# A change to a kernel

A Trainium2 kernel in raw Bass. Each change is traced through the code before it is run; then its result is given, and at the end why.

## The inputs

From the reference program:

~~~python
D_MODEL = 2048
BATCH = 1
SEQ = 256
DEPTH = 2
MEM_TOKENS = 256
EPS = 1e-6
ROPE_THETA = 10000.0
Q_BLOCK = 128
MLA_HEADS = D_MODEL // 256
QK_NOPE_DIM = 128
QK_ROPE_DIM = 64
QK_HEAD_DIM = QK_NOPE_DIM + QK_ROPE_DIM
V_HEAD_DIM = 128
Q_LORA_RANK = D_MODEL // 4
KV_LORA_RANK = D_MODEL // 8
MLA_WIDTH = MLA_HEADS * V_HEAD_DIM
CONV_WIDTH = D_MODEL // 4
CONV_K = 3
MEM_HEADS = 4
MEM_HEAD_DIM = D_MODEL // 16
MEM_WIDTH = MEM_HEADS * MEM_HEAD_DIM
MIX_WIDTH = MLA_WIDTH + CONV_WIDTH + MEM_WIDTH
IN_SPLITS = (Q_LORA_RANK, KV_LORA_RANK, QK_ROPE_DIM, CONV_WIDTH, CONV_WIDTH, CONV_WIDTH, MEM_WIDTH, MIX_WIDTH)
IN_COLS = Q_LORA_RANK + KV_LORA_RANK + QK_ROPE_DIM + 3 * CONV_WIDTH + MEM_WIDTH + MIX_WIDTH
DEPTH_2 = 1
GRID_W = 64
CTX_LEN = 256
N_MIXERS = 3
N_MOD = 6
MLP_HIDDEN = 4 * D_MODEL
NORM_EPS = 1e-6
FNET_GROUPS = 8
FNET_GROUP_DIM = D_MODEL // FNET_GROUPS
HGRN_EXPAND = 128
HGRN_HEADS = D_MODEL // HGRN_EXPAND
HGRN_DK = HGRN_EXPAND
HGRN_CHUNK = 16
def setup_inputs(seed=0):
    out = dict(first_inputs(seed))
    for name, value in second_inputs(seed + 1).items():
        if name != "x":
            out[name + "_2"] = value
    return out
def setup_inputs(seed=0):
    import zlib
    import numpy as np
    out = dict(_drawn_inputs(seed))
    spreads = {}
    factors = {'q_norm_g': 8.0, 'kv_norm_g': 8.0, 'mem_norm_g': 8.0, 'b_mod_2': 6.4, 'norm_g_2': 4.31}
    for name, (base, spread) in spreads.items():
        noise = np.random.default_rng([zlib.crc32(name.encode()), seed]).standard_normal(out[name].shape)
        drawn = base * np.exp(spread * noise) if base else spread * noise
        out[name] = __import__('jax').numpy.asarray(drawn.astype(out[name].dtype))
    for name, factor in factors.items():
        out[name] = (out[name] * factor).astype(out[name].dtype)
    return out
~~~

## The kernel

This version passes the check below. Parts that the changes do not touch are left out, as marked.

~~~python
from contextlib import ExitStack
import concourse.bass as bass
from concourse import mybir
F32 = mybir.dt.float32
F32R = mybir.dt.float32r
I32 = mybir.dt.int32
BF16 = mybir.dt.bfloat16
ALU = mybir.AluOpType
ACT = mybir.ActivationFunctionType
AX_X = mybir.AxisListType.X
P = 128
D = 2048
SEQ = 256
MT = SEQ // P
KT = D // P
DEPTH = 2
HEADS, NOPE, ROPE, VD = 8, 128, 64, 128
QHEAD = NOPE + ROPE
# ... lines 19 to 33 left out
UNITW = 2048
RAW = 4
HIR = 4
AHEAD = 3
# ... lines 38 to 45 left out
UNIT_AT = [sum(g[3] for g in GROUPS[:i]) for i in range(NG + 1)]
LU = UNIT_AT[-1]
LH = 2 * LU
H_AT = [2 * u for u in UNIT_AT]
# ... lines 50 to 53 left out
FN_H = DEPTH * LH
ML_H = FN_H + 32
END_H = ML_H + 4 * 64
# ... lines 57 to 64 left out
    return l * len(ACT_READS) + sum(r <= g for r in ACT_READS)
def dve_reads(l, g):
# ... lines 67 to 73 stand in the diff
def stage_end(step):
    return min(s + 8 for s in BY_TOKEN if step < s + 8)
GATE_PART = (2, 0, 1, 3)
QK_AT = [59 + 3 * h for h in range(HEADS)] + [84 + 3 * h for h in range(MH)]
NH = HEADS + MH
# ... lines 79 to 91 left out
MEM_HEAD = {f: LH - 10 + 2 * f for f in range(4)}
MOD_PASS = ((0, 4, 0), (2 * D, 2, 64), (3 * D, 4, 96), (5 * D, 2, 160))
MOD_UNITS = 192
MRING = 3
MOD_LEAD = 4
M3_BUSY = {q + PV_LAG for q in QK_AT}
# ... lines 98 to 103 stand in the diff
            if l == 0 and s in HEAVY_FIRST:
# ... lines 105 to 113 stand in the diff
                yield ML_H + 64 * q + s
def may_sum(step):
    if step < FN_H:
# ... lines 117 to 123 stand in the diff
    return max(c for c, p in enumerate(MOD_PASS) if p[2] <= j)
def mod_plan():
    units, sums, free = {}, {}, -1
    for step in mod_slots():
        if len(units) == MOD_UNITS or step <= free:
            continue
# ... lines 130 to 135 stand in the diff
    return units, sums
MOD_AT, MOD_SUM = mod_plan()
assert len(MOD_AT) == MOD_UNITS and len(MOD_SUM) == len(MOD_PASS)
MOD_END = {c: step for step, c in MOD_SUM.items()}
# ... lines 140 to 147 stand in the diff
INV_TURN = 0.15915494309189535
ROUNDER = 12582912.0
TURN_PARTS = (6.28125, 0.001934051513671875, 1.255422830581665e-06, 2.430840251310684e-10)
def half_of(step):
    if step >= FN_H:
        return 1024
    g = GROUPS[group_of(step % LH)]
    return g[2] * g[4] // 2
# ... lines 156 to 161 stand in the diff
        def at(name, shape, kb, dt=F32):
            return nc.alloc_sbuf_tensor_at(name, shape, dt, offset=origin + int(kb * 1024))
        def sem(name):
            return ctx.enter_context(nc.semaphore(name))
        H = at("H", [P, 2, KT, SEQ], 0, F32R)
        Y = at("Y", [P, 2, KT, SEQ], 32, F32R)
        Hhi, Hlo, Yhi, Ylo = H[:, 0], H[:, 1], Y[:, 0], Y[:, 1]
        raw = [at(f"raw{i}", [P, UNITW], 64 + 8 * i) for i in range(RAW)]
        wlo = [at(f"wlo{i}", [P, UNITW], 64 + 8 * i, F32R) for i in range(RAW)]
        whi = [at(f"whi{i}", [P, UNITW // 2], 96 + 4 * i, F32R) for i in range(HIR)]
        X = at("X", [P, MT, D], 112)
        A = 128
# ... lines 174 to 185 left out
        xn = at("xn", [P, MT, D], A + 12)
        csx = at("csx", [P, MT, 2 * SEQ], A + 36)
        otok = at("otok", [P, MT, D], A + 12)
# ... lines 189 to 208 left out
        msq = at("msq", [P, KT, SEQ], 32)
        memh = at("memh", [P, 8, SEQ], A + 28, F32R)
# ... lines 211 to 216 stand in the diff
        cross = at("cross", [P, CT, SEQ], A + 4)
        xhalf = [at(f"xhalf{i}", [P, 2, SEQ], 60 + 2 * i) for i in range(2)]
# ... lines 219 to 221 left out
        fin = at("fin", [P, MT, D], A + 36)
        warm = at("warm", [P, SEQ], A + 54, F32R)
# ... lines 224 to 230 stand in the diff
        sel = at("sel", [P, 8], m + 0.53125)
        gs = at("gs", [P, G_CONST], m + 0.5625)
# ... lines 233 to 241 left out
        sc = at("sc", [P, 96], m + 1.96875)
        SS, MS, RS = 0, 4, 8
        LS, LM, LR = 12, 16, 20
        NM, RSUM, RINV = 24, 28, 32
        OM, OR = 46, 48
        POW, EPSC, MX = 50, 52, 54
        PS, PN, XP, XN = 64, 5, 80, 3
        cvx = at("cvx", [P, 96], m + 2.34375)
        assert origin + (m + 2.71875) * 1024 <= nc.sbuf_top
        banks = ctx.enter_context(nc.psum_tensor("banks", [P, 8, 512], F32))
        flat_banks = banks.rearrange("p b n -> p (b n)")
        acc = [flat_banks[:, 1024 * i:1024 * (i + 1)] for i in range(2)]
        M = [banks[:, 4 + i, :] for i in range(4)]
        pair = [flat_banks[:, 1024 * i:1024 * (i + 1)] for i in range(4)]
        MODCOL = 480
        def bank(g):
            return banks[:, g, :]
        raw_in = [sem(f"raw_in{i}") for i in range(RAW)]
# ... lines 260 to 262 left out
        third_in, second_hi, second_lo, warm_set = map(sem, ("third_in", "second_hi", "second_lo", "warm_set"))
        hi_ready, lo_ready, half_used = sem("hi_ready"), sem("lo_ready"), sem("half_used")
        acc_act, acc_dve = sem("acc_act"), sem("acc_dve")
# ... lines 266 to 269 left out
        vec_in, rope_in, c_in, dft_in = map(sem, ("vec_in", "rope_in", "c_in", "dft_in"))
# ... lines 271 to 275 left out
        x_ss, x_rstd, x_xn, x_T, x_hi, x_lo = map(sem, ("x_ss", "x_rstd", "x_xn", "x_T", "x_hi", "x_lo"))
# ... lines 277 to 280 left out
        S_ready, mx_ready, nm_ready, exp_ready, inv_ready, P_ready, PT_done, PT_out, PV_done, o_out = map(sem, (
            "S_ready", "mx_ready", "nm_ready", "exp_ready", "inv_ready", "P_ready", "PT_done", "PT_out", "PV_done", "o_out"))
        g_tanh, y_val, y_hi, y_lo = map(sem, ("g_tanh", "y_val", "y_hi", "y_lo"))
        row_sq, o_ms, o_rstd, x_new, x_ms = map(sem, ("row_sq", "o_ms", "o_rstd", "x_new", "x_ms"))
        mod_in = [sem(f"mod_in{i}") for i in range(MRING)]
        mod_used, mod_T, mod_out = map(sem, ("mod_used", "mod_T", "mod_out"))
# ... lines 287 to 298 stand in the diff
        fin_step, stored = sem("fin_step"), sem("stored")
# ... lines 300 to 311 stand in the diff
            return (sems[1], k // 2 + 1) if k % 2 else (sems[0], k // 2 + 1)
        def weight_rows(w, k0, nk, c0, n):
            return w[k0 * P:(k0 + nk) * P, c0:c0 + n].rearrange("(k p) n -> p k n", p=P)
        def slot(u, nk, n):
            return raw[u % RAW][:, 0:nk * n].rearrange("p (k n) -> p k n", k=nk)
# ... lines 317 to 321 left out
        def split_hi(act, step):
            u, n = step // 2, half_of(step)
            arrived, n_in = loaded(step)
            act.wait_ge(arrived, n_in)
            if step >= HIR:
                act.wait_ge(half_used, free_after(step))
            nc.scalar.activation(hi_part(step, n), raw[u % RAW][:, (step % 2) * n:(step % 2) * n + n],
# ... lines 329 to 335 stand in the diff
        def mm(o, a, b, start, stop):
            return nc.tensor.matmul(o, a, b, start=start, stop=stop, skip_group_check=True)
        def halves(step, width, nk):
            n = nk * width
            hi = hi_part(step, n).rearrange("p (k n) -> p k n", n=width)
            lo = wlo[step // 2 % RAW][:, (step % 2) * n:(step % 2) * n + n].rearrange("p (k n) -> p k n", n=width)
            return hi, lo
        def fm_half(step, ps, act_in, cols, k0, nk, first, last, width, only=None):
# ... lines 344 to 353 left out
        def tm_half(step, ps, act_in, k0, nk, first, last, width, tokens=range(MT)):
            hi, lo = halves(step, width, nk)
            ah, al = act_in
            for kk in range(nk):
                k = k0 + kk
                for t in tokens:
                    o = ps[:, t * 512:t * 512 + width]
                    tok = slice(t * P, (t + 1) * P)
                    mm(o, ah[:, k, tok], hi[:, kk, :], first and kk == 0, False)
                    mm(o, ah[:, k, tok], lo[:, kk, :], False, False)
                    w = mm(o, al[:, k, tok], hi[:, kk, :], False, last and kk == nk - 1)
            return w
# ... lines 366 to 381 left out
        def pair_half(step, b0, k0, nk, first, last, only=None):
# ... lines 383 to 411 left out
            return ngs[:, i * KT:(i + 1) * KT]
        block = ctx.enter_context(nc.Block())
# ... lines 414 to 429 stand in the diff
                sp.dma_start(memx[:, 4 * b:4 * b + 4, :], memt[4 * b:4 * b + 4].rearrange("k p n -> p k n")).then_inc(mem_in[b], 16)
            for k in range(4):
                sp.dma_start(memx[:, k, :], memt[k]).then_inc(mem_in[0] if k == 3 else mem_first[k], 16)
                sp.dma_start(raw[0][:, 512 * k:512 * (k + 1)], w_mk[0][k * P:(k + 1) * P, 0:512]).then_inc(tile_loaded(k)[0], 16)
            for k in range(2):
                sp.dma_start(raw[1][:, 512 * k:512 * (k + 1)], w_mv[0][k * P:(k + 1) * P, 0:512]).then_inc(second_in[k], 16)
            sp.dma_start(raw[1][:, 1024:2048].rearrange("p (k n) -> p k n", k=2), weight_rows(w_mv[0], 2, 2, 0, 512)).then_inc(raw_in[1], 16)
            for l in range(DEPTH):
# ... lines 438 to 440 left out
                for g, (name, kind, width, units, nk) in enumerate(GROUPS):
                    for i in range(units):
                        at_unit = UNIT_AT[g] + i
# ... lines 444 to 467 left out
                        else:
                            w, c0 = src[name]
                            if name == "gate":
                                of = g - G_OF[name]
                                c0 = C_GATE + (2 * GATE_PART[of // 2] + of % 2 - of) * width
# ... lines 473 to 478 stand in the diff
                        if l + 1 < DEPTH:
                            sp.dma_start(gs[:, :], small[l + 1]).then_inc(small_in, 16)
                        else:
                            sp.dma_start(cs[:, :, :], dft.rearrange("(t p) n -> p t n", p=P)).then_inc(dft_in, 16)
                        sp.dma_start(post[:, :], post_g[l:l + 1, :].partition_broadcast(P)).then_inc(post_in, 16)
                    if g == G_OF["wo"] + 1 and l + 1 < DEPTH:
# ... lines 485 to 499 stand in the diff
                        u = ML_H // 2 + 32 * q + 4 * n + i
                        w = w_mlp_in[:, D * q:D * (q + 1)] if n < 4 else w_mlp_out[D * q:D * (q + 1), :]
                        load_unit(sp, u, slot(u, 4, 512), weight_rows(w, 4 * i, 4, 512 * (n % 4), 512))
                        load_mods(2 * u - MOD_LEAD)
            for i in range(len(LAST) * MT):
                sp.wait_ge(x_new, 10 + i + 1)
# ... lines 506 to 509 left out
        def _(pool):
# ... lines 511 to 517 left out
            def power(m0, r0, done, n=1):
                nc.gpsimd.tensor_tensor(sc[:, r0:r0 + n], sc[:, m0:m0 + n], sc[:, POW:POW + n], ALU.pow).then_inc(done, 1)
# ... lines 520 to 523 left out
            for l in range(DEPTH):
# ... lines 525 to 528 left out
                rstd(SS + 2, MS + 2, RS + 2, x_rstd)
                if l == 0:
                    pool.wait_ge(mem_ss, 1)
                    rstd(SS, MS, RS, mem_rstd)
# ... lines 533 to 545 stand in the diff
                nc.scalar.activation(junk[:, :], X[:, t, :], ACT.Square, scale=D ** -0.5,
                                     accum_out=sc[:, SS + 2 + t:SS + 3 + t]).then_inc(sq_step, 1)
# ... lines 548 to 552 left out
            def row_squares(tiles, n):
                for t in range(MT):
                    row_square(tiles[t], n, t)
            def x_squares(stage, t):
                for c in range(2):
                    act.wait_ge(x_new, 2 + 4 * stage + 2 * t + c + 1)
                    nc.scalar.activation(junk[:, 1024 * c:1024 * (c + 1)], X[:, t, 1024 * c:1024 * (c + 1)], ACT.Square, scale=D ** -0.5,
                                         accum_out=sc[:, XP + XN * t + c:XP + XN * t + c + 1]).then_inc(x_part, 1)
# ... lines 561 to 567 stand in the diff
                if l == 0:
# ... lines 569 to 573 left out
                nc.scalar.activation(memh[:, f % 8, :], mem_tile(l, f), ACT.Copy,
                                     scale=gs[:, KT + f:KT + f + 1]).then_inc(mem_hi, 1)
# ... lines 576 to 667 left out
            for l in range(DEPTH):
                base = l * LH
                for s in range(LH):
# ... lines 671 to 768 left out
                    for h in range(NH):
                        b = h % 2
                        if s == QK_AT[h] + 1:
                            act.wait_ge(inv_ready, l * NH + h + 1)
                            for t in range(MT):
                                w = nc.scalar.activation(prob[:, b, t, :], prob[:, b, t, :], ACT.Copy,
                                                         scale=sc[:, RINV + 2 * b + t:RINV + 2 * b + t + 1])
                            w.then_inc(P_ready, 1)
            for t in range(MT):
# ... lines 778 to 785 stand in the diff
                act.wait_ge(ab_ps, g + 1)
# ... lines 787 to 819 stand in the diff
                    act.wait_ge(x2_lo, p - 1)
                for f in (2 * p, 2 * p + 1):
                    nc.scalar.activation(vtmp[:, f % 4, :], x2_place(f), ACT.Identity, scale=A2[:, f:f + 1],
# ... lines 823 to 868 left out
        def _(dve):
            def tt(o, a, b, op):
                return nc.vector.tensor_tensor(o, a, b, op)
# ... lines 872 to 896 left out
            def token_residual(stage, t, a, gain):
                dve.wait_ge(row_sq, 2 * (4 * (DEPTH + stage) - 1) + t + 1)
                nc.vector.tensor_reduce(sc[:, OM + t:OM + t + 1], sc[:, PS + PN * t:PS + PN * t + PN], AX_X, ALU.add).then_inc(o_ms, 1)
                tt(otok[:, t, 1536:], a[:, t * 512:(t + 1) * 512], gain[:, 1536:], ALU.mult).then_inc(row_out, 1)
                dve.wait_ge(row_out, 2 * stage + t + 1)
                dve.wait_ge(o_rstd, DEPTH - 1 + 2 * stage + t + 1)
                for c in (slice(0, D // 2), slice(D // 2, D)):
                    nc.vector.scalar_tensor_tensor(X[:, t, c], otok[:, t, c], sc[:, OR + t:OR + t + 1], X[:, t, c],
                                                   ALU.mult, ALU.add).then_inc(x_new, 1)
            def token_norm(stage, t):
                dve.wait_ge(x_part, 4 * stage + 2 * t + 2)
                nc.vector.tensor_reduce(sc[:, MS + 2 + t:MS + 3 + t], sc[:, XP + XN * t:XP + XN * t + XN], AX_X, ALU.add).then_inc(x_ms, 1)
                dve.wait_ge(x_rstd, DEPTH + 2 * stage + t + 1)
# ... lines 910 to 916 left out
            def mod_unit(at_step):
                j = MOD_AT[at_step]
                c = pass_of(j)
                _, groups, j0 = MOD_PASS[c]
                dve.wait_ge(mod_in[j % MRING], 16 * (j // MRING + 1))
                co = (0 if groups == 4 else 64) + j - j0
                co = cvx[:, co:co + 1]
                if j == 0:
                    dve.wait_ge(cv_ready, 1)
                if j == j0:
                    if c:
                        dve.wait_ge(mod_T, c)
                    nc.vector.tensor_scalar(modacc[:, :], modw[j % MRING][:, :], co, None, ALU.mult).then_inc(mod_used, 1)
                else:
                    dve.wait_ge(mod_used, j)
                    nc.vector.scalar_tensor_tensor(modacc[:, :], modw[j % MRING][:, :], co, modacc[:, :],
                                                   ALU.mult, ALU.add).then_inc(mod_used, 1)
            def mod_added(at_step):
                if at_step - 1 in MOD_SUM:
                    c = MOD_SUM[at_step - 1]
                    col, groups, _ = MOD_PASS[c]
                    dve.wait_ge(mod_T, c + 1)
                    cols = modT[:, col // P:col // P + 8 * groups].rearrange("p (e t) -> p e t", e=groups)
                    tt(cols, M[3][:, MODCOL:MODCOL + 8 * groups].rearrange("p (t e) -> p e t", e=groups), cols, ALU.add).then_inc(mod_out, 1)
# ... lines 941 to 1050 left out
            for l in range(DEPTH):
                base = l * LH
                for s in range(LH):
# ... lines 1054 to 1164 left out
                    if l == DEPTH - 1 and s == GATE_ROW[0]:
                        dve.wait_ge(mod_out, 2)
                        tt(R[:, 0:KT], mod(2), ng(1), ALU.mult).then_inc(r_ready, 1)
                        nc.vector.scalar_tensor_tensor(A1[:, :], mod(1), 1.0, ng(0), ALU.add, ALU.mult)
                        nc.vector.tensor_scalar(S1[:, :], mod(0), float(SEQ), None, ALU.mult)
                    for i in range(8):
# ... lines 1171 to 1176 stand in the diff
                token_residual(0, t, acc[acc_of(NG - 1)], post)
                token_norm(0, t)
# ... lines 1179 to 1226 stand in the diff
                tt(Hlo[:, 2 * p:2 * p + 2, :], vtmp[:, 2 * p % 4:2 * p % 4 + 2, :], Hhi[:, 2 * p:2 * p + 2, :].bitcast(F32),
                   ALU.subtract).then_inc(x2_lo, 1)
            for f, rounded, left in ((0, x2_hi0, x2_lo0), (1, x2_hi, x2_lo)):
                dve.wait_ge(rounded, 1)
                tt(Hlo[:, f, :], vtmp[:, f, :], Hhi[:, f, :].bitcast(F32), ALU.subtract).then_inc(left, 1)
# ... lines 1232 to 1243 left out
            for q in range(4):
                base = ML_H + 64 * q
                for s in range(65 if q < 3 else 64):
# ... lines 1247 to 1270 left out
                    if s in (40, 48, 56, 64):
# ... lines 1272 to 1277 left out
                        else:
                            dve.wait_ge(acc_dve, DVE1 + 4 * q)
                            tt(part, mine, part, ALU.add).then_inc(acc_dve, 1)
            dve.wait_ge(acc_dve, DVE1 + 12)
            dve.wait_ge(fin_step, 3)
# ... lines 1283 to 1289 stand in the diff
                dve.wait_ge(row_out, 4 + t + 1)
                tt(fin[:, t, last], otok[:, t, last], rowb[:, last], ALU.mult).then_inc(fin_step, 1)
                dve.wait_ge(row_sq, 2 * (4 * DEPTH + 4 + 3) + t + 1)
                nc.vector.tensor_reduce(sc[:, OM + t:OM + t + 1], sc[:, PS + PN * t:PS + PN * t + PN], AX_X, ALU.add).then_inc(o_ms, 1)
# ... lines 1294 to 1299 left out
        def _(pe):
            def first_tile(k):
                hi, lo = halves(k // 2, 512, 2)
                made, n_made = first_part((first_hi, hi_ready), k)
# ... lines 1304 to 1310 left out
                made, n_made = first_part((first_lo, lo_ready), k)
# ... lines 1312 to 1337 left out
            def mod_sums(at_step):
                c = MOD_SUM[at_step]
                groups = MOD_PASS[c][1]
                pe.wait_ge(mod_used, MOD_LAST[c])
                pe.wait_ge(sel_set, 1)
                own = sel[:, 0:4] if groups == 4 else sel[:, 4:6]
                for t in range(8):
                    i = mm(M[3][:, MODCOL + groups * t:MODCOL + groups * (t + 1)], modacc[:, t * P:(t + 1) * P], own, True, True)
                i.then_inc(mod_T, 1)
            for l in range(DEPTH):
                base = l * LH
                for s in range(LH if l + 1 < DEPTH else LH - 8):
# ... lines 1350 to 1508 left out
                    w.then_inc(half_used, 1)
            def by_token(stage, ps, act_in):
                for t in range(MT):
                    for i in range(8):
                        step = BY_TOKEN[stage] + i
# ... lines 1514 to 1520 stand in the diff
                        elif i == 7:
                            w.then_inc(token_done, 1)
            pe.wait_ge(acc_act, act_reads(DEPTH - 1, NG - 3))
            pe.wait_ge(acc_dve, dve_reads(DEPTH - 1, NG - 3))
            by_token(0, acc[acc_of(NG - 1)], (Yhi, Ylo))
            even, odd = slice(0, P + 1), slice(P + 1, SEQ)
# ... lines 1527 to 1529 left out
            for t in range(MT):
                pe.wait_ge(csx_ready, t + 1)
                for g in (0, 1, 4, 5, 6, 7, 2, 3) if t == 0 else range(KT // 2):
                    if t == 0 and g in (2, 3):
                        pe.wait_ge(row_out, g - 1)
                    for j in range(2):
                        f = 2 * g + j
                        o = bank(g)[:, j * SEQ:(j + 1) * SEQ]
                        rows_of = X[:, t, f * P:(f + 1) * P]
                        mm(o[:, even], rows_of, csx[:, t, 0:P + 1], j == 0 and t == 0, False)
# ... lines 1540 to 1581 stand in the diff
                if f == 4:
                    pe.wait_ge(x2_xn, 4)
# ... lines 1584 to 1588 left out
            for q in range(4):
                for s in range(64 if q < 3 else 56):
# ... lines 1591 to 1613 left out
                    if q == 0 and 1 <= s < 8:
# ... lines 1615 to 1621 stand in the diff
                            pe.wait_ge(x2_lo0, 1)
# ... lines 1623 to 1630 left out
                    if q == 0 and s < 4:
                        pe.wait_ge(x2_xn, 2 + len(XN_PART))
                        pe.wait_ge(x2_val, 2 * s + 2)
                        for f in (8 + 2 * s, 9 + 2 * s):
                            for t in range(MT):
# ... lines 1636 to 1642 stand in the diff
    from concourse.bass_utils import run_bass_kernel_spmd
# ... lines 1644 to 1646 left out
    pad = np.zeros((DEPTH, P, G_CONST - C_CONV - 3 * CT), np.float32)
# ... lines 1648 to 1675 left out
~~~

## The check

Each version is built for the chip and then run in the instruction-level simulator with its race detector on. The run must end, and the outputs must be finite and agree with the reference within bounds. A version can fail by a data race, a semaphore race, a deadlock, NaN or inf, wrong values, a read of memory that it has not written, or a refusal by the build. The simulator fills memory that was never written with NaN and refuses most reads of bytes that still belong to an earlier tile. The race detector takes semaphore waits and drains, with what follows from them, as order. Queue order serves between TensorE's matmuls and transposes, except in the row-tile case below; on another engine it does not order a compute instruction's write after an earlier compute instruction's read, whatever the distance. It also counts as data races, when nothing orders them, two engines on one PSUM bank and 32-partition quadrant, reads included; two matmuls from different row tiles of one tiling mode into one bank and quadrant; and two Pool instructions in which different Q7 cores both read or both write the same 16 partitions, the cores being counted from each operand's start partition. A wait on an engine's compute instruction covers its earlier compute instructions. Most reads of SBUF or PSUM bytes last written under another tensor's name are refused, padding included.

## Change 1, to the kernel above

~~~diff
--- before.py
+++ after.py
@@ -67,7 +67,9 @@
     return l * len(DVE_READS) + sum(r <= g for r in DVE_READS)
 ACT0, DVE0 = act_reads(DEPTH - 1, NG - 1), dve_reads(DEPTH - 1, NG - 1)
 DVE1 = DVE0 + 4
-BY_TOKEN = (FN_H - 8, ML_H - 8, END_H - 8)
+BY_TOKEN = (FN_H - 8, END_H - 8)
+def made(step):
+    return step + 1 - (ML_H - FN_H if step >= ML_H else 0)
 def free_after(step):
     late = any(s + 4 <= step < s + 8 for s in BY_TOKEN)
     return step - (2 if late else 1) * HIR + 1
@@ -98,6 +100,9 @@
 HEAVY = ({21, 24, 26, 28, 30, 31, 32, 33, 39, 40, 41, 42, 44, 45, 46, 48, 49, 51, 52, 54, 55, 56, 63} | set(range(64, 69)) | {72, 77, 84, 91, 98, 119, 126, 133}
          | {e + i for e in (88, 96, 104, 112) for i in range(2)} | {120, 128, 136})
 HEAVY_FIRST = {18}
+DFT_MODS = [FN_H - 1 + (i + 1) / 16 for i in range(12)]
+TURN_AT = tuple(range(16, 48))
+BEFORE_MLP = ML_H - 0.5
 def mod_slots():
     for l in range(DEPTH):
         for s in range(LH):
@@ -105,9 +110,9 @@
                 continue
             if (18 <= s < 139 and s not in HEAVY or l and s in (3, 6, 7)) and l * LH + s < BY_TOKEN[0] - 3:
                 yield l * LH + s
-    for s in range(1, 22):
-        if s % 8:
-            yield FN_H + s
+    yield from DFT_MODS
+    for s in (2, 5, 13, 15, 21):
+        yield FN_H + s
     for q in range(2):
         for s in range(64):
             if s % 8 in (2, 3, 5, 6) and (q or s > 8):
@@ -117,7 +122,7 @@
         s = step % LH
         return 18 <= s < LH - 1 and s not in M3_BUSY and s - 1 not in M3_BUSY and step < BY_TOKEN[0] - 1
     if step < ML_H:
-        return step < BY_TOKEN[1] - 1
+        return step == BEFORE_MLP
     return 37 <= (step - ML_H) % 64 <= 44
 MOD_LAST = [p[2] for p in MOD_PASS[1:]] + [MOD_UNITS]
 def pass_of(j):
@@ -130,6 +135,8 @@
         units[step] = len(units)
         if len(units) in MOD_LAST:
             free = step + 3
+            if FN_H <= step < ML_H:
+                free = BEFORE_MLP
             while not may_sum(free):
                 free += 1
             sums[free] = MOD_LAST.index(len(units))
@@ -140,8 +147,8 @@
 CV_AT = (4, 5, 9, 10)
 ANG_AT = (6, 8, 12, 15)
 GATE_ROW = (114, 116, 118, 121)
-assert MOD_END[1] < LH + GATE_ROW[0] and MOD_END[2] < BY_TOKEN[1]
-IDLE = 24
+assert MOD_END[1] < LH + GATE_ROW[0] and MOD_END[2] == BEFORE_MLP
+IDLE = (12, 2)
 XN_PART = (slice(0, 512), slice(512, 1024), slice(1024, D))
 LAST = (slice(0, D // 2), slice(D // 2, 3 * D // 4), slice(3 * D // 4, D))
 PI = 3.1415925
@@ -156,6 +163,7 @@
 def build_program(nc, x, memt, positions, small, w_in, w_uq, w_ukv, w_mk, w_mv, w_o, post_g,
                   consts, rope_c, dft, cvec, bmod, ng2, w_mod, w_fnet, w_mlp_in, w_mlp_out, out):
     scratch = nc.dram_tensor("mod_rows", [2 * KT, P], F32).ap()
+    backward = nc.dram_tensor("backward", [HEADS, P, D], F32).ap()
     ctx = ExitStack()
     with ctx:
         origin = nc.sbuf_base + (-nc.sbuf_base) % 64
@@ -211,6 +219,12 @@
         meml = at("meml", [P, 8, SEQ], A + 36, F32R)
         post = at("post", [P, D], A + 44)
         AB = at("AB", [P, KT, SEQ], 32)
+        PQ = at("PQ", [P, HEADS, SEQ], 0)
+        P0 = at("P0", [HEADS, SEQ], 16)
+        w0 = at("w0", [HEADS, D], 17)
+        own0 = at("own0", [P, 2 * HEADS], 30)
+        dscale = at("dscale", [P, 2], 30.25)
+        folded = [at(f"folded{i}", [P, 2, UNITW // 4], 96 + 4 * i) for i in range(HIR)]
         pq = at("pq", [P, 2, 2, SEQ], 48)
         mix = at("mix", [P, 2, 2, SEQ], 52)
         rowb = at("rowb", [P, D], A + 52)
@@ -224,7 +238,7 @@
         modw = [at(f"modw{i}", [P, 1024], A + 61 + 4 * i) for i in range(MRING)]
         modacc = at("modacc", [P, 1024], A + 73)
         cs = at("cs", [P, MT, 2 * SEQ], A + 32)
-        early = [at(f"early{i}", [P, 4, 1024], kb, F32R) for i, kb in enumerate((0, 32, 0))]
+        early = [at(f"early{i}", [P, 4, 1024], kb, F32R) for i, kb in enumerate((0, 0))]
         m = A + 77
         ident = at("ident", [P, P], m)
         ones = at("ones", [P, 8], m + 0.5)
@@ -287,12 +301,13 @@
         r_ready, r_T, rows_ready, rows_out = map(sem, ("r_ready", "r_T", "rows_ready", "rows_out"))
         row_in = [sem(f"row_in{i}") for i in range(2)]
         token_done, row_out, x_part = map(sem, ("token_done", "row_out", "x_part"))
-        csx_ready, ab_ps, ab_out, ab_val, f_ps, f_pq, f_mix, f_hi, f_lo = map(sem, (
-            "csx_ready", "ab_ps", "ab_out", "ab_val", "f_ps", "f_pq", "f_mix", "f_hi", "f_lo"))
+        csx_ready, ab_ps, ab_out, ab_val, f_ps, f_pq = map(sem, (
+            "csx_ready", "ab_ps", "ab_out", "ab_val", "f_ps", "f_pq"))
         x2_xn, x2_T, x2_val, x2_hi, x2_lo = map(sem, ("x2_xn", "x2_T", "x2_val", "x2_hi", "x2_lo"))
         x_copied, x_sum, conv_in, conv_out = map(sem, ("x_copied", "x_sum", "conv_in", "conv_out"))
         sel_set, cv_T, cv_ready = sem("sel_set"), sem("cv_T"), sem("cv_ready")
         x2_T0, x2_T1, x2_hi0, x2_lo0 = map(sem, ("x2_T0", "x2_T1", "x2_hi0", "x2_lo0"))
+        fold_ready, f_mix, tok_T = map(sem, ("fold_ready", "f_mix", "tok_T"))
         first_hi, first_lo = sem("first_hi"), sem("first_lo")
         mem_first = [sem(f"mem_first{i}") for i in range(3)]
         m_cross, m_pre, m_sq, m_hi, m_lo = map(sem, ("m_cross", "m_pre", "m_sq", "m_hi", "m_lo"))
@@ -300,12 +315,14 @@
         def flat(ap):
             return ap.rearrange("p h n -> p (h n)")
         def load_unit(sp, u, dst, src):
-            if u >= RAW:
+            if FN_H <= 2 * (u - RAW) < ML_H:
+                sp.wait_ge(fold_ready, 2 * (u - RAW) - FN_H + 2)
+            elif u >= RAW:
                 sp.wait_ge(half_used, 2 * (u - RAW) + 2)
             sp.dma_start(dst, src).then_inc(raw_in[u % RAW], 16)
         def loaded(step):
             u = step // 2
-            return (third_in, 16) if step == 4 else (raw_in[u % RAW], 16 * (u // RAW + 1))
+            return (third_in, 16) if step == 4 else (raw_in[u % RAW], 16 * (u // RAW + 1 + (RAW if step >= ML_H else 0)))
         def tile_loaded(k):
             return (raw_in[0] if k == 3 else tile_in[k], 16)
         def first_part(sems, k):
@@ -329,7 +346,7 @@
                                  ACT.Copy).then_inc(hi_ready, 1)
         def split_lo(dve, step):
             u, n = step // 2, half_of(step)
-            dve.wait_ge(hi_ready, step + 1)
+            dve.wait_ge(hi_ready, made(step))
             part = slice((step % 2) * n, (step % 2) * n + n)
             nc.vector.tensor_tensor(wlo[u % RAW][:, part], raw[u % RAW][:, part],
                                     hi_part(step, n).bitcast(F32), ALU.subtract).then_inc(lo_ready, 1)
@@ -414,16 +431,22 @@
         @block.sync
         def _(sp):
             mem_w = (w_mk, w_mv)
+            def load_mod(at_step):
+                j = MOD_AT[at_step]
+                if j >= MRING:
+                    sp.wait_ge(mod_used, j - MRING + 1)
+                col, groups, j0 = MOD_PASS[pass_of(j)]
+                n, k = P // groups, (j - j0) * (P // groups)
+                sp.dma_start(modw[j % MRING][:, :], w_mod[k:k + n, col:col + 1024 * groups].rearrange(
+                    "n (e c) -> n e c", e=groups)).then_inc(mod_in[j % MRING], 16)
             def load_mods(step):
                 for s in (step, step + 1):
                     if s in MOD_AT:
-                        j = MOD_AT[s]
-                        if j >= MRING:
-                            sp.wait_ge(mod_used, j - MRING + 1)
-                        col, groups, j0 = MOD_PASS[pass_of(j)]
-                        n, k = P // groups, (j - j0) * (P // groups)
-                        sp.dma_start(modw[j % MRING][:, :], w_mod[k:k + n, col:col + 1024 * groups].rearrange(
-                            "n (e c) -> n e c", e=groups)).then_inc(mod_in[j % MRING], 16)
+                        load_mod(s)
+            def turn_rows(i):
+                n = P // len(TURN_AT)
+                sp.dma_start(backward[:, i * n:(i + 1) * n, :], w_fnet.rearrange("(h r) n -> h r n", h=HEADS)[
+                    :, SEQ - 1 - i * n:SEQ - 1 - (i + 1) * n:-1, :]).then_inc(vec_in, 16)
             def load_mem(b):
                 sp.dma_start(memr[:, b % 2, :, :], memt[4 * b:4 * b + 4].rearrange("k p n -> p k n")).then_inc(memr_in[b % 2], 16)
             def load_memx(b):
@@ -473,6 +496,8 @@
                             load_unit(sp, u, slot(u, nk, width),
                                       weight_rows(w, i * nk, nk, c0 + (g - G_OF[name]) * width, width))
                         load_mods(2 * u - MOD_LEAD)
+                        if l == DEPTH - 1 and at_unit in TURN_AT:
+                            turn_rows(TURN_AT.index(at_unit))
                     if g == G_OF["wo"] - 1:
                         sp.wait_ge(o_out, l * NH + NH)
                         sp.wait_ge(conv_step, 12 * l + 12)
@@ -485,15 +510,28 @@
                         sp.wait_ge(y_lo, l * 4 + 4)
                         load_mem(0)
                         load_mem(1)
-            for i in range(4):
-                u = FN_H // 2 + i
-                load_unit(sp, u, slot(u, 4, 512), weight_rows(w_fnet, 4 * i, 4, 0, 512))
-                load_mods(2 * u - MOD_LEAD)
-            for n in range(1, 4):
-                for i in range(4):
-                    u = FN_H // 2 + 4 * n + i
-                    load_unit(sp, u, slot(u, 4, 512), weight_rows(w_fnet, 4 * i, 4, 512 * n, 512))
-                    load_mods(2 * u - MOD_LEAD)
+            rows_of_head = w_fnet.rearrange("(h r) n -> r h n", h=HEADS)
+            def load_pairs(v):
+                u, n, i = FN_H // 2 + v, v // 4, v % 4
+                if v < RAW:
+                    sp.wait_ge(half_used, 2 * (u - RAW) + 2)
+                else:
+                    sp.wait_ge(fold_ready, 2 * (v - RAW) + 2)
+                pairs = raw[u % RAW].rearrange("p (h e n) -> p h e n", h=2, e=2)
+                two, cols = slice(2 * i, 2 * i + 2), slice(512 * n, 512 * n + 512)
+                sp.dma_start(pairs[:, :, 0, :], rows_of_head[1:P + 1, two, cols]).then_inc(raw_in[u % RAW], 16)
+                sp.dma_start(pairs[:, :, 1, :], backward.rearrange("h p n -> p h n")[:, two, cols]).then_inc(raw_in[u % RAW], 16)
+            for at_step in DFT_MODS[:3]:
+                load_mod(at_step)
+            sp.wait_ge(vec_in, 32 + 16 * len(TURN_AT))
+            for v in range(16):
+                load_pairs(v)
+                if v == 0:
+                    sp.dma_start(w0[:, :], w_fnet.rearrange("(h r) n -> h r n", h=HEADS)[:, 0, :]).then_inc(vec_in, 16)
+                if v == RAW - 1:
+                    for at_step in DFT_MODS[3:]:
+                        load_mod(at_step)
+                load_mods(FN_H + 2 * v - MOD_LEAD)
             for q in range(4):
                 for n in range(8):
                     for i in range(4):
@@ -533,13 +571,21 @@
                 for i in range(2):
                     pool.wait_ge(lat[i]["ss"], l + 1)
                     rstd(LS + 2 * i, LM + 2 * i, LR + 2 * i, lat[i]["rstd"])
-            for stage in range(3):
-                for t in range(MT):
-                    pool.wait_ge(o_ms, DEPTH - 1 + 2 * stage + t + 1)
-                    power(OM + t, OR + t, o_rstd)
-                    if stage < 2:
-                        pool.wait_ge(x_ms, 2 * stage + t + 1)
-                        power(MS + 2 + t, RS + 2 + t, x_rstd)
+            def row_rstd(stage, t):
+                pool.wait_ge(o_ms, DEPTH - 1 + 2 * stage + t + 1)
+                power(OM + t, OR + t, o_rstd)
+            def token_rstd(stage, t):
+                pool.wait_ge(x_ms, 2 * stage + t + 1)
+                power(MS + 2 + t, RS + 2 + t, x_rstd)
+            for t in range(MT):
+                row_rstd(0, t)
+                token_rstd(0, t)
+            for t in range(MT):
+                row_rstd(1, t)
+            for t in range(MT):
+                token_rstd(1, t)
+            for t in range(MT):
+                row_rstd(2, t)
         @block.scalar
         def _(act):
             def square(t, n):
@@ -561,7 +607,7 @@
                 act.wait_ge(x_part, 4 * stage + 2 * t + 2)
             def token_end(stage, t):
                 if t == 0:
-                    act.wait_ge(token_done, stage + 1)
+                    act.wait_ge(token_done, 1)
                 else:
                     act.wait_ge(half_used, BY_TOKEN[stage] + 8)
             def round_mem(l, f):
@@ -778,8 +824,6 @@
                 token_end(0, t)
                 row_square(acc[acc_of(NG - 1)][:, t * 512:(t + 1) * 512], 3, t)
                 x_squares(0, t)
-            for s in range(AHEAD):
-                split_hi(act, FN_H + s)
             act.wait_ge(row_sq, 2 * 4 * DEPTH)
             act.sem_inc(acc_act, 1)
             for g in range(KT // 2):
@@ -787,33 +831,34 @@
                 for f in (2 * g, 2 * g + 1):
                     w = nc.scalar.activation(AB[:, f, :], bank(g)[:, f % 2 * SEQ:(f % 2 + 1) * SEQ], ACT.Copy, scale=A1[:, f:f + 1])
                 w.then_inc(ab_out, 1)
-            for g in range(KT // 2 + 2):
-                if g < KT // 2:
-                    act.wait_ge(f_ps, g + 1)
-                    if g >= 2:
-                        act.wait_ge(f_mix, g - 1)
-                    nc.scalar.activation(flat(pq[:, g % 2, :, :]), bank(g), ACT.Copy).then_inc(f_pq, 1)
-                if g >= 2:
-                    act.wait_ge(f_mix, g - 1)
-                    nc.scalar.activation(Hhi[:, 2 * g - 4:2 * g - 2, :], mix[:, g % 2, :, :], ACT.Copy).then_inc(f_hi, 1)
-            for s in range(32):
-                if FN_H + s + AHEAD < ML_H:
-                    split_hi(act, FN_H + s + AHEAD)
-                if s and s % 8 == 0:
-                    n = s // 8 - 1
-                    act.wait_ge(half_used, FN_H + s)
-                    row_squares([acc[n % 2][:, t * 512:(t + 1) * 512] for t in range(MT)], n)
-                    act.wait_ge(row_sq, 2 * (4 * DEPTH + n) + 2)
-                    act.sem_inc(acc_act, 1)
+            for h in range(HEADS):
+                act.wait_ge(f_ps, h + 1)
+                nc.scalar.activation(PQ[:, h, :], bank(h)[:, 0:SEQ], ACT.Copy, scale=dscale[:, 0:1]).then_inc(f_pq, 1)
+            act.wait_ge(f_ps, HEADS + 1)
+            nc.scalar.activation(P0[:, 0:P + 1], bank(0)[0:HEADS, 0:P + 1], ACT.Copy).then_inc(f_pq, 1)
+            def columns_out(r):
+                act.wait_ge(f_ps, HEADS + 1 + r + 1)
+                if r >= 2:
+                    act.wait_ge(f_mix, r - 1)
+                nc.scalar.activation(flat(pq[:, r % 2, :, :]), bank(4 + r % 4), ACT.Copy).then_inc(f_pq, 1)
+            for n in range(3):
+                columns_out(2 * n)
+                columns_out(2 * n + 1)
+                act.wait_ge(tok_T, n + 1)
+                row_squares([acc[n % 2][:, t * 512:(t + 1) * 512] for t in range(MT)], n)
+                act.wait_ge(row_sq, 2 * (4 * DEPTH + n) + 2)
+                act.sem_inc(acc_act, 1)
+            split_hi(act, ML_H)
+            split_hi(act, ML_H + 1)
+            columns_out(6)
+            columns_out(7)
+            act.wait_ge(tok_T, 4)
             for t in range(MT):
-                token_end(1, t)
                 row_square(acc[1][:, t * 512:(t + 1) * 512], 3, t)
-                x_squares(1, t)
-                if t == 0:
-                    split_hi(act, ML_H)
-                    split_hi(act, ML_H + 1)
             act.wait_ge(row_sq, 2 * 4 * (DEPTH + 1))
             act.sem_inc(acc_act, 1)
+            for t in range(MT):
+                x_squares(1, t)
             def x2_value(p):
                 act.wait_ge(x2_T, p)
                 if p >= 2:
@@ -1171,6 +1216,8 @@
                         part_of = s - H_AT[G_OF["gate"] + i + 1]
                         if 1 <= part_of < (3 if i == 7 else 4):
                             gate_ended(l, i, part_of)
+            for at_step in DFT_MODS[:3]:
+                mod_unit(at_step)
             dve.wait_ge(acc_dve, DVE0 - 1)
             dve.wait_ge(dft_in, 16)
             for t in range(MT):
@@ -1179,48 +1226,82 @@
                 nc.vector.tensor_scalar(csx[:, t, :], cs[:, t, :], sc[:, RS + 2 + t:RS + 3 + t], None, ALU.mult).then_inc(csx_ready, 1)
             dve.wait_ge(row_out, 2)
             dve.sem_inc(acc_dve, 1)
-            for s in range(AHEAD):
-                split_lo(dve, FN_H + s)
+            nc.vector.memset(own0[:, 0:HEADS - 1], 0.0)
+            nc.vector.memset(own0[:, HEADS - 1:HEADS], 1.0)
+            nc.vector.memset(own0[:, HEADS:2 * HEADS], 0.0)
+            nc.vector.tensor_scalar(dscale[:, 0:1], ident[:, P - 1:P], -0.5, 1.0, ALU.mult, ALU.add)
+            def fold(s):
+                v = s // 2
+                dve.wait_ge(raw_in[v % RAW], 16 * (FN_H // 2 // RAW) + 32 * (v // RAW + 1))
+                dve.wait_ge(half_used, free_after(FN_H + s))
+                first, second = (raw[v % RAW][:, 1024 * (s % 2) + 512 * e:1024 * (s % 2) + 512 * e + 512] for e in range(2))
+                tt(folded[s % HIR][:, 0, :], first, second, ALU.add)
+                tt(folded[s % HIR][:, 1, :], first, second, ALU.subtract).then_inc(fold_ready, 1)
+            def unfold(r):
+                dve.wait_ge(f_pq, HEADS + 1 + r + 1)
+                if r >= 2:
+                    dve.wait_ge(tok_T, r // 2)
+                both_out, both = mix[:, r % 2, :, :], pq[:, r % 2, :, :]
+                even, odd = both[:, :, 1:P], both[:, :, P + 1:]
+                nc.vector.tensor_copy(both_out[:, :, 0:P + 1:P], both[:, :, 0:P + 1:P])
+                tt(both_out[:, :, 1:P], even, odd, ALU.subtract)
+                tt(both_out[:, :, SEQ - 1:P:-1], even, odd, ALU.add).then_inc(f_mix, 1)
+            for at_step in DFT_MODS[3:8]:
+                mod_unit(at_step)
             for g in range(KT // 2):
                 dve.wait_ge(ab_out, g + 1)
                 tt(AB[:, 2 * g:2 * g + 2, 0], AB[:, 2 * g:2 * g + 2, 0], S1[:, 2 * g:2 * g + 2], ALU.add).then_inc(ab_val, 1)
-            for g in range(KT // 2 + 2):
-                if g >= 2:
-                    dve.wait_ge(f_hi, g - 1)
-                    tt(Hlo[:, 2 * g - 4:2 * g - 2, :], mix[:, g % 2, :, :], Hhi[:, 2 * g - 4:2 * g - 2, :].bitcast(F32),
-                       ALU.subtract).then_inc(f_lo, 1)
-                if g < KT // 2:
-                    if g >= 2:
-                        dve.wait_ge(f_lo, g - 1)
-                    dve.wait_ge(f_pq, g + 1)
-                    both_out, both = mix[:, g % 2, :, :], pq[:, g % 2, :, :]
-                    even, odd = both[:, :, 1:P], both[:, :, P + 1:]
-                    nc.vector.tensor_copy(both_out[:, :, 0:P + 1:P], both[:, :, 0:P + 1:P])
-                    tt(both_out[:, :, 1:P], even, odd, ALU.subtract)
-                    tt(both_out[:, :, SEQ - 1:P:-1], even, odd, ALU.add).then_inc(f_mix, 1)
+            for s in range(AHEAD):
+                fold(s)
+                mod_unit(DFT_MODS[8 + s])
+            mod_unit(DFT_MODS[11])
             for s in range(32):
-                mod_added(FN_H + s)
-                if FN_H + s + AHEAD < ML_H:
-                    split_lo(dve, FN_H + s + AHEAD)
+                if s + AHEAD < 32:
+                    fold(s + AHEAD)
                 mod_step(FN_H + s)
                 if s and s % 8 == 0:
+                    unfold(s // 4 - 2)
+                    unfold(s // 4 - 1)
+                if s > 8 and s % 8 == 4:
                     i = s // 8 - 1
                     if i == 0:
                         dve.wait_ge(row_in[0], 16)
+                    dve.wait_ge(tok_T, i + 1)
                     scaled_rows(acc[i % 2], rowb, i, 2 * (4 * DEPTH + i)).then_inc(acc_dve, 1)
+            split_lo(dve, ML_H)
+            split_lo(dve, ML_H + 1)
+            unfold(6)
+            unfold(7)
+            dve.wait_ge(acc_dve, DVE0 + 3)
+            dve.wait_ge(tok_T, 4)
+            for t in range(MT):
+                tt(otok[:, t, 1536:], acc[1][:, t * 512:(t + 1) * 512], rowb[:, 1536:], ALU.mult).then_inc(row_out, 1)
+                dve.wait_ge(row_sq, 2 * (4 * (DEPTH + 1) - 1) + t + 1)
+                nc.vector.tensor_reduce(sc[:, OM + t:OM + t + 1], sc[:, PS + PN * t:PS + PN * t + PN], AX_X, ALU.add).then_inc(o_ms, 1)
+            def token_mean(t):
+                dve.wait_ge(x_part, 4 + 2 * t + 2)
+                nc.vector.tensor_reduce(sc[:, MS + 2 + t:MS + 3 + t], sc[:, XP + XN * t:XP + XN * t + XN], AX_X, ALU.add).then_inc(x_ms, 1)
+            def normed(t, c):
+                nc.vector.tensor_scalar(xn[:, t, c], X[:, t, c], sc[:, RS + 2 + t:RS + 3 + t], None, ALU.mult).then_inc(x2_xn, 1)
+            low, high = slice(0, D // 2), slice(D // 2, D)
+            for t in range(MT):
+                dve.wait_ge(row_out, 2 + t + 1)
+                dve.wait_ge(o_rstd, DEPTH - 1 + 2 + t + 1)
+                for c in (low, high):
+                    nc.vector.scalar_tensor_tensor(X[:, t, c], otok[:, t, c], sc[:, OR + t:OR + t + 1], X[:, t, c],
+                                                   ALU.mult, ALU.add).then_inc(x_new, 1)
+                    if t and c == low:
+                        token_mean(0)
+            mod_added(BEFORE_MLP + 1)
             dve.wait_ge(mod_out, 3)
             nc.vector.scalar_tensor_tensor(A2[:, :], mod(4), 1.0, ng(2), ALU.add, ALU.mult)
-            dve.wait_ge(acc_dve, DVE0 + 3)
-            for t in range(MT):
-                if t:
-                    split_lo(dve, ML_H)
-                token_residual(1, t, acc[1], rowb)
-                if t:
-                    split_lo(dve, ML_H + 1)
-                token_norm(1, t)
-                for c in XN_PART if t else (slice(0, D // 2), slice(D // 2, D)):
-                    nc.vector.tensor_scalar(xn[:, t, c], X[:, t, c], sc[:, RS + 2 + t:RS + 3 + t], None, ALU.mult).then_inc(x2_xn, 1)
-            dve.wait_ge(row_out, 4)
+            dve.wait_ge(x_rstd, DEPTH + 2 + 1)
+            normed(0, low)
+            token_mean(1)
+            normed(0, high)
+            dve.wait_ge(x_rstd, DEPTH + 2 + 2)
+            for c in XN_PART:
+                normed(1, c)
             dve.sem_inc(acc_dve, 1)
             def x2_rest(p):
                 dve.wait_ge(x2_hi, p + 1)
@@ -1283,7 +1364,7 @@
             last = slice(3 * 512, D)
             for t in range(MT):
                 if t == 0:
-                    dve.wait_ge(token_done, 3)
+                    dve.wait_ge(token_done, 2)
                 else:
                     dve.wait_ge(half_used, END_H)
                 tt(otok[:, t, last], pair[3][:, t * 512:(t + 1) * 512], otok[:, t, last], ALU.add).then_inc(row_out, 1)
@@ -1514,7 +1595,7 @@
                         if t == 0:
                             if stage == 0:
                                 pe.wait_ge(y_lo, (DEPTH - 1) * 4 + GATE_PART.index(i // 2) + 1)
-                            pe.wait_ge(lo_ready, step + 1)
+                            pe.wait_ge(lo_ready, made(step))
                         w = tm_half(step, ps, act_in, 2 * i, 2, i == 0, i == 7, 512, [t])
                         if t:
                             w.then_inc(half_used, 1)
@@ -1540,42 +1621,75 @@
                         i = mm(o[:, odd], rows_of, csx[:, t, SEQ + 1:SEQ + P], False, t == MT - 1)
                     if t == MT - 1:
                         i.then_inc(ab_ps, 1)
-            for g in range(KT // 2):
-                pe.wait_ge(ab_val, g + 1)
-                for j in range(2):
-                    o = bank(g)[:, j * SEQ:(j + 1) * SEQ]
-                    for i in range(2):
-                        mm(o[:, even], cs[:, i, j * P:(j + 1) * P], AB[:, 2 * g + i, even], j == 0 and i == 0, False)
-                        w = mm(o[:, odd], cs[:, i, SEQ + j * P:SEQ + (j + 1) * P], AB[:, 2 * g + i, odd], False, i == 1)
+            for h in range(HEADS):
+                pe.wait_ge(ab_val, h + 1)
+                o = bank(h)
+                for i in range(2):
+                    mm(o[:, 0:P + 1], cs[:, i, 1:P + 1], AB[:, 2 * h + i, even], i == 0, False)
+                    w = mm(o[:, P + 1:SEQ], cs[:, i, SEQ + 1:SEQ + P + 1], AB[:, 2 * h + i, odd], False, i == 1)
                 w.then_inc(f_ps, 1)
-            for s in range(24):
-                n = s // 8
-                step = FN_H + s
-                if step in MOD_SUM:
-                    pe.wait_ge(f_pq, KT // 2)
-                    mod_sums(step)
-                if s % 8 == 0:
+            pe.wait_ge(f_pq, 1)
+            for h in range(HEADS):
+                for i in range(2):
+                    w = mm(bank(0)[0:HEADS, even], own0[:, HEADS - 1 - h:2 * HEADS - 1 - h], AB[:, 2 * h + i, even],
+                           h == 0 and i == 0, h == HEADS - 1 and i == 1)
+            w.then_inc(f_ps, 1)
+            def tokens_of(n):
+                if n < 2:
+                    pe.wait_ge(f_pq, 2 * n + 2)
+                    pe.wait_ge(f_pq, HEADS + 1)
+                else:
+                    pe.wait_ge(acc_act, ACT0 + n - 1)
+                    pe.wait_ge(acc_dve, DVE0 + n - 1)
+                for c in range(4):
+                    if c % 2 == 0:
+                        pe.wait_ge(f_mix, 2 * n + c // 2 + 1)
+                    for t in range(MT):
+                        w = nc.tensor.transpose(acc[n % 2][:, t * 512 + c * P:t * 512 + (c + 1) * P],
+                                                mix[:, c // 2, c % 2, t * P:(t + 1) * P], ident[:, :])
+                w.then_inc(tok_T, 1)
+            for s in range(32):
+                n, h = s // 8, s % 8
+                if s > 8 and h == 3:
+                    tokens_of(n - 1)
+                if h == 0:
                     if n < 2:
-                        pe.wait_ge(f_pq, 2 * n + 2)
+                        pe.wait_ge(f_pq, 6 + 2 * n)
                     else:
-                        pe.wait_ge(acc_act, ACT0 + n - 1)
-                        pe.wait_ge(acc_dve, DVE0 + n - 1)
-                pe.wait_ge(f_lo, min(s + 1, KT // 2))
-                pe.wait_ge(lo_ready, step + 1)
-                tm_half(step, acc[n % 2], (Hhi, Hlo), 2 * (s % 8), 2, s % 8 == 0, s % 8 == 7, 512).then_inc(half_used, 1)
+                        pe.wait_ge(f_pq, HEADS + 1 + 2 * (n - 2) + 2)
+                if n == 0:
+                    pe.wait_ge(f_pq, h + 1)
+                if h == 7:
+                    pe.wait_ge(f_pq, HEADS + 1)
+                    pe.wait_ge(vec_in, 48 + 16 * len(TURN_AT))
+                pe.wait_ge(fold_ready, s + 1)
+                both = folded[s % HIR]
+                for c in range(4):
+                    o = bank(4 + 2 * (n % 2) + c // 2)[:, c % 2 * SEQ:(c % 2 + 1) * SEQ]
+                    cols = slice(c * P, (c + 1) * P)
+                    mm(o[:, even], both[:, 0, cols], PQ[:, h, even], h == 0 and c % 2 == 0, False)
+                    w = mm(o[:, odd], both[:, 1, cols], PQ[:, h, odd], False, h == 7)
+                    if c == 3:
+                        w.then_inc(half_used, 1)
+                    if h == 7:
+                        w = mm(o[:, even], w0[:, 512 * n + c * P:512 * n + (c + 1) * P], P0[:, even], False, True)
+                        if c % 2:
+                            w.then_inc(f_ps, 1)
+            tokens_of(3)
+            mod_sums(BEFORE_MLP)
             def x2_tile(f, t):
                 return nc.tensor.transpose(x2_place(f)[:, t * P:(t + 1) * P], xn[:, t, f * P:(f + 1) * P], ident[:, :])
-            pe.wait_ge(acc_act, ACT0 + 2)
-            pe.wait_ge(acc_dve, DVE0 + 2)
-            by_token(1, acc[1], (Hhi, Hlo))
-            pe.wait_ge(mod_out, 3)
+            def idle(n):
+                for i in range(n):
+                    mm(bank(i % 2)[:, 0:SEQ], PQ[:, 0, 0:P], PQ[:, 0, :], True, True)
+            pe.wait_ge(acc_act, ACT0 + 3)
             pe.wait_ge(acc_dve, DVE0 + 3)
+            idle(IDLE[0])
             pe.wait_ge(x2_xn, 1)
             for f in range(8):
                 x2_tile(f, 0)
-            pe.wait_ge(acc_act, ACT0 + 3)
-            for i in range(IDLE):
-                mm(banks[:, i % 2, :], Hhi[:, 0, 0:P], Hhi[:, 0:2, :], True, True)
+            idle(IDLE[1])
+            pe.wait_ge(mod_out, 3)
             pe.wait_ge(x2_xn, 3)
             x2_tile(0, 1).then_inc(x2_T0, 1)
             for f in range(2, 8):
@@ -1615,7 +1729,7 @@
                         pe.wait_ge(x2_lo, s + 1)
                     if n == 4:
                         pe.wait_ge(m_lo, 4 * q + (s - 32) // 2 + 1)
-                    pe.wait_ge(lo_ready, step + 1)
+                    pe.wait_ge(lo_ready, made(step))
                     k0 = 2 * (s % 8)
                     if n < 4:
                         if step == ML_H:
@@ -1636,7 +1750,7 @@
                                 w = x2_tile(f, t)
                         w.then_inc(x2_T, 1)
             pe.wait_ge(m_pre, 16)
-            by_token(2, pair[3], (Yhi, Ylo))
+            by_token(1, pair[3], (Yhi, Ylo))
 def kernel(**inputs):
     import numpy as np
     import concourse.bacc as bacc
~~~

### Trace

1. The hunks, in order.
- `BY_TOKEN` loses its middle stage; `made(step)` subtracts 32 from `ML_H` on.
- `DFT_MODS`, `TURN_AT` (16..47), `BEFORE_MLP`; new mod slots; pass 2 is summed at `BEFORE_MLP`; `IDLE` becomes a pair.
- DRAM `backward`; SBUF `PQ` (0 to 8 KiB), `P0` (16), `w0` (17 to 25), `own0`, `dscale` (30), `folded` over `whi` (96 + 4i); `early` drops to two.
- Semaphores `fold_ready`, `tok_T` added; `f_hi`, `f_lo` removed.
- `load_unit`, `loaded`, `split_lo` recounted.
- SP: `turn_rows`, `load_pairs`, the `w0` load, all on `vec_in` or `raw_in`.
- Pool: reordered `power` calls.
- ScalarE: `PQ`, `P0`, `columns_out`, squares after `tok_T`.
- VectorE: constants, `fold`, `unfold`, inlined residual and norm.
- TensorE: per-head DFT, `P0` matmuls, `tokens_of`, folded matmuls, `idle`, `by_token(1)`.

2. Counts. `18 <= s < 139` and `MEM_HEAD` point to `LH` near 144; the exact value is left out. `raw_in`: the Fourier stage now gives 32 per unit, four units per slot, so 64 extra per slot, which equals `16 * RAW` in `loaded`. `fold(0)` waits for `16 * (FN_H // 2 // RAW) + 32`, both DMAs of the unit. `load_pairs(4)` waits `fold_ready >= 2`, the two folds of unit 0. The first MLP unit has `2 * (u - RAW) - FN_H = 24` and waits 26, folds 24 and 25 of unit 12. `half_used` still rises once per step. These agree.

3. `vec_in`. The 32 `turn_rows` add 512 to the first 32; SP waits `32 + 16 * len(TURN_AT)` = 544 before reading `backward`, then `w0` brings 560 = `48 + 512`, TensorE's wait. Both waits are full counts. Earlier waits on 32 are left out. Indices: i = 0 gives rows 255..252, i = 31 gives 131..128, so `backward[h, p]` is row 255 − p, paired with row p + 1; p = 127 pairs row 128 with itself, hence the 0.5 in `dscale`.

4. `own0` and `dscale`. Who orders their writes before the readers? The memsets and `tensor_scalar` carry no increment, but `ab_val` is incremented by later VectorE instructions; TensorE waits `ab_val >= h + 1`, and ScalarE waits `f_ps`, which follows. A wait on an engine's compute instruction covers its earlier compute instructions, so the reads are closed. The old bytes are `Hlo`, last read by TensorE before `by_token(0)`, which VectorE follows through `row_sq`.

5. `w0` DMA, 17 to 25 KiB, over `Hlo`. `load_pairs(0)` first waits `half_used >= FN_H - 6`, the second t = 1 step of `by_token(0)`, whose operands are `Yhi`, `Ylo`; every TensorE reader of `H` precedes it. SP's earlier waits on `o_out` and `conv_step` cover part of the other readers; the rest are left out. Later, `Hlo[:, 0]` overwrites `P0` after `x2_hi0`, downstream of `x2_T0` on TensorE, after the last `P0` matmul.

6. PSUM in the DFT. `bank(h)` is rewritten after `ab_val >= h + 1`, after ScalarE's `ab_out`. The `P0` group into `bank(0)` waits `f_pq >= 1`. Round 0 writes banks 4, 5 after `f_pq >= 6`, round 1 banks 6, 7 after 8, rounds 2 and 3 after 11 and 13, the `columns_out` of banks 4, 5 and 6, 7. Flags: `start` on c = 0 and c = 2 clears each bank's bits, columns are disjoint, later heads add. The `w0` matmul has K = 8 at partition 0, one row tile only. `tokens_of(0)` waits `f_pq >= 9`, past the `P0` read of bank 0.

7. `M[3]` is bank 7. `mod_sums(BEFORE_MLP)` follows `tokens_of(3)`, which waited `f_mix >= 8`, hence `f_pq >= 17`, the read of bank 7. `mod_added` waits `mod_T >= 3`. `idle` in banks 0, 1 follows `acc_act >= ACT0 + 3` and `acc_dve >= DVE0 + 3`. Which banks `x2_place` names is left out.

8. `folded` ring. `fold(s)` waits `free_after(FN_H + s)` = `FN_H + s - 3`, step s − 4 done on the same slot. `split_hi(act, ML_H)` waits `ML_H - 3`, step 28, slot 0; the next waits step 29. `split_lo(dve, ML_H)` follows `hi_ready`, which follows the new load.

9. `mix` and `pq`. `unfold(r)` for r ≥ 2 waits `tok_T >= r // 2`, the transposes that read both slots; `tok_T` follows `f_mix`, so VectorE's own earlier writes are covered too. `columns_out(r)` waits `f_mix >= r - 1`. `AB` (32 to 48 KiB) does not overlap `pq` (48 to 52) or `mix` (52 to 56).

10. Deadlock run. VectorE s = 8: `fold(11)` needs step 7 done; `unfold(0)` needs `f_pq >= 10`, from `f_ps >= 10` at step 7. TensorE s = 11 runs `tokens_of(0)` with `f_mix` 2. VectorE s = 12 waits `tok_T >= 1` and ScalarE's squares, then gives `DVE0 + 1`. `tokens_of(2)` at s = 27 needs `ACT0 + 1`, `DVE0 + 1`, both given; `tokens_of(3)` needs `DVE0 + 2` from s = 20. ScalarE's `split_hi(ML_H)` needs the MLP load, which needs `fold_ready >= 26` (VectorE s = 22). Mod loads: `DFT_MODS[3:]` are issued after `load_pairs(3)`, which needs `half_used >= FN_H` only, and VectorE consumes them before the folds. `load_mod(FN_H + 5)` follows `load_pairs(4)`, needing fold 1, earlier than its use. `FN_H + 21` is loaded after v = 12, needing fold 17 at s = 14. No cycle appears.

11. Same-engine hazards in the tail. The reduce into `OM + t` follows stage 0's `power` through `o_rstd`. `otok[:, t, 1536:]` was `xn`/`otok` bytes; its reads are behind `row_out >= 3 + t`. `normed(0, low)` writes `xn[:, 0]` over `otok[:, 0]`, read by the t = 0 residuals: `token_mean(0)` waited `x_part >= 6`, after `x_new >= 8`. `normed(1, c)` follows `x_part >= 8`, after `x_new >= 10`. The removed `wait_ge(row_out, 4)` is replaced by the t = 1 wait for 4. `token_done` for the last stage is now 2; ScalarE's wait of 1 is weaker if reused there, though VectorE's reduce waits `row_sq`.

12. Values. `PQ` even part holds cosines of channels 1..128, odd part sines; sum and difference weights give the even and odd halves, `P0` with `w0` supplies channel 0, unscaled, which holds only if row 0 of the cosine table is 1; the table's scale is left out. `S1` enters column 0 as before. The matmuls are plain fp32.

13. Weighing. Every printed wait traced closes its hazard and no count disagrees. Remaining risks, in order: the negative-step DRAM read in `turn_rows` at build, an unseen reader under `w0`, the `token_done` wait if reused, the table scale. The riskiest new access is `fold` overwriting `folded` under TensorE, closed by `dve.wait_ge(half_used, free_after(FN_H + s))`. The forecast is a pass.

Verdict before the run: it passes the check (chance of passing: 62 in 100).

### Result

The version failed with a data race.

~~~text
PsumBankConflict: PSUM bank conflict (core 0): Activation READ(banks) and the earlier DVE READ(banks) both use PSUM bank 2, partitions 0-31, and nothing orders them: the earlier instruction is DVE instruction #925 and engine Activation is only synchronized with DVE instructions through #924.
Prior Instruction I-5996 : DVE TensorTensor wait:S[tok_T]>=4 out=[dt.float32@otok_79_set+1536:[[4096, 128], [1, 512]]] in=[dt.float32@banks_set+1024:[[4096, 128], [1, 512]], dt.float32@rowb_116_set+1536:[[2048, 128], [1, 512]]] op=AluOpType.mult  update:S[row_out]++1
Current Instruction I-3010 : ACT Activation wait:S[tok_T]>=4 out=[dt.bfloat16@junk_72_set+1024:[[2048, 128], [1, 512]], dt.float32@sc_145_set+67:[[96, 128], [1, 1]]] in=[dt.float32@banks_set+1024:[[4096, 128], [1, 512]], 0, 0.02209708691207961, 0] func=ActivationFunctionType.Square  update:S[row_sq]++1
~~~

## Trying a fix

The message puts two reads of `banks` at offset 1024, which is `acc[1]`, t = 0, in bank 2: VectorE's `tt(otok[:, t, 1536:], ...)` and ScalarE's `row_square(acc[1]...)`. Both start on `tok_T` >= 4 and nothing orders one after the other. Before the change, `token_residual` waited for `row_sq` before that multiply. The inlined loop puts the multiply first, ahead of its `row_sq` wait, and this order set the fault off. The three earlier blocks give 2 * (4 * DEPTH + 2) + 2 = 22 squares, so the wait for 22 + t + 1 is the right count. A repair can order the two reads of each bank, here by putting VectorE's read after ScalarE's. Moving the existing wait up does this per token and needs no new semaphore. The other printed reader, `scaled_rows`, is handed its own `row_sq` base and likely waits on it.

~~~diff
--- before.py
+++ after.py
@@ -1276,6 +1276,6 @@
             dve.wait_ge(tok_T, 4)
             for t in range(MT):
+                dve.wait_ge(row_sq, 2 * (4 * (DEPTH + 1) - 1) + t + 1)
                 tt(otok[:, t, 1536:], acc[1][:, t * 512:(t + 1) * 512], rowb[:, 1536:], ALU.mult).then_inc(row_out, 1)
-                dve.wait_ge(row_sq, 2 * (4 * (DEPTH + 1) - 1) + t + 1)
                 nc.vector.tensor_reduce(sc[:, OM + t:OM + t + 1], sc[:, PS + PN * t:PS + PN * t + PN], AX_X, ALU.add).then_inc(o_ms, 1)
             def token_mean(t):
~~~

For t = 0 VectorE reads bank 2 only after square 23, and for t = 1 bank 3 only after square 24, so the two engines no longer meet on a bank. ScalarE's squares wait for `tok_T` alone, not for `row_out`, so no cycle arises. No count changes. What remains is a fault in the later tail or in left-out lines that the first message hid, such as the reordered norm or an unseen reader. Chance of passing: 80 in 100.

The patched version passed the check.

The run confirms that the moved wait ends the reported conflict and that nothing else fails the check; the patched version was not run on a chip. The patch cures the fault and gives up only the overlap of VectorE's multiply with ScalarE's square of the same t. Holding ScalarE's square back on `row_out` would also serve. "The three earlier blocks give" 22 is wrong: they add 6 to 16. The remark on `scaled_rows` guesses at left-out lines.

## Why change 1 failed

The rule, stated by the check and by the Trainium skill page "PSUM — Partial Sum Buffer", is that two engines may not touch one bank and quadrant unordered, reads included. What protected this pair before the change was the `row_sq` wait at the head of `token_residual`.

A chip would be harmed when the reads overlap, which is likely since one increment releases both: the page reports `PSUM_COLLISION` and wrong data for ScalarE-read against VectorE-read (not run).

The trace in hindsight. Step 11 visited the faulty instruction but examined only its output: "`otok[:, t, 1536:]` was `xn`/`otok` bytes; its reads are behind `row_out >= 3 + t`". Its PSUM input was never examined. The step's heading, "Same-engine hazards in the tail", names only same-engine pairs, and steps 6 and 7 did not set one reader of a bank against another.

The printed code showed it: `act.wait_ge(tok_T, 4)` and `dve.wait_ge(tok_T, 4)` are each followed directly by a read of `acc[1][:, t * 512:(t + 1) * 512]`.

Step 13's "Every printed wait traced closes its hazard" covered only the pairs traced, and none of its four listed risks was this fault. One phrase of step 10 is false without bearing on the failure: of `DFT_MODS[3:]`, "VectorE consumes them before the folds" holds only for `DFT_MODS[3:8]`, since `mod_unit(DFT_MODS[8 + s])` comes after `fold(s)` and `DFT_MODS[11]` after all three of those folds; they need only units 0 and 1, which are loaded earlier, so no cycle follows.

To carry over. When a helper is inlined or its lines are reordered, compare the position of each wait with the original, and check each instruction's PSUM inputs as well as its output. Where ScalarE and VectorE both read one PSUM bank in the same 32-partition quadrant after the same TensorE semaphore, that semaphore does not order the two reads, and a further wait, direct or through other waits, must put one after the other.
